# A change to a kernel

A Trainium2 kernel in Tile. Each change is traced through the code before it is run; then its result is given, and at the end why.

## The inputs

From the reference program:

~~~python
D_MODEL = 1024
BATCH = 1
SEQ = 256
DEPTH = 1
CHUNK = 64
D_A = D_MODEL
CONV_A_WIDTH = 31
D_B = D_MODEL
CONV_B_WIDTH = 3
D_C = D_MODEL
POOL_WINDOWS = (2, 4, 8, 16)
N_POOL_GROUPS = len(POOL_WINDOWS)
GROUP_C = D_C // N_POOL_GROUPS
N_BRANCHES = 3
IN_COLS = 2 * D_A + 3 * D_B + D_C + N_BRANCHES * D_MODEL
N_EXPERTS = 16
N_EXPERT_GROUPS = 4
EXPERTS_PER_GROUP = N_EXPERTS // N_EXPERT_GROUPS
TOP_K = 2
D_EXPERT = D_MODEL // 2
LN_EPS = 1e-5
DEEPNORM_ALPHA = (2 * DEPTH) ** 0.25
DEEPNORM_BETA = (8 * DEPTH) ** -0.25
kernel_name = "hybrid_conv_pool_gated_moe_trunk"
_drawn_inputs = setup_inputs
def setup_inputs(seed: int = 0) -> dict:
    key = jax.random.key(seed)
    ks = jax.random.split(key, 24)
    f32 = jnp.float32
    def nrm(k, shape, scale):
        return jax.random.normal(k, shape, f32) * scale
    L = DEPTH
    return {
        "x": nrm(ks[0], (BATCH, SEQ, D_MODEL), 1.0),
        "w_in": nrm(ks[1], (L, D_MODEL, IN_COLS), D_MODEL ** -0.5),
        "b_in": nrm(ks[2], (L, IN_COLS), 0.01),
        "conv_a_w": nrm(ks[3], (L, CONV_A_WIDTH, D_A), CONV_A_WIDTH ** -0.5),
        "conv_a_b": nrm(ks[4], (L, D_A), 0.01),
        "ln_a_g": 1.0 + nrm(ks[5], (L, D_A), 0.01),
        "ln_a_b": nrm(ks[6], (L, D_A), 0.01),
        "w_a_out": nrm(ks[7], (L, D_A, D_MODEL), D_A ** -0.5 * DEEPNORM_BETA),
        "conv_b_w": nrm(ks[8], (L, CONV_B_WIDTH, D_B), CONV_B_WIDTH ** -0.5),
        "w_b_out": nrm(ks[9], (L, D_B, D_MODEL), D_B ** -0.5 * DEEPNORM_BETA),
        "w_c_group": nrm(ks[10], (L, N_POOL_GROUPS, GROUP_C, GROUP_C), GROUP_C ** -0.5 * DEEPNORM_BETA),
        "c_scale": 1.0 + nrm(ks[11], (L, D_C), 0.01),
        "w_o": nrm(ks[12], (L, D_MODEL, D_MODEL), D_MODEL ** -0.5 * DEEPNORM_BETA),
        "b_o": nrm(ks[13], (L, D_MODEL), 0.01),
        "ln1_g": 1.0 + nrm(ks[14], (L, D_MODEL), 0.01),
        "ln1_b": nrm(ks[15], (L, D_MODEL), 0.01),
        "w_router": nrm(ks[16], (D_MODEL, N_EXPERTS), D_MODEL ** -0.5),
        "b_router": nrm(ks[17], (N_EXPERTS,), 0.01),
        "w_exp_gate": nrm(ks[18], (L, N_EXPERTS, D_MODEL, D_EXPERT), D_MODEL ** -0.5),
        "w_exp_up": nrm(ks[19], (L, N_EXPERTS, D_MODEL, D_EXPERT), D_MODEL ** -0.5),
        "w_exp_down": nrm(ks[20], (L, N_EXPERTS, D_EXPERT, D_MODEL), D_EXPERT ** -0.5 * DEEPNORM_BETA),
        "ln2_g": 1.0 + nrm(ks[21], (L, D_MODEL), 0.01),
        "ln2_b": nrm(ks[22], (L, D_MODEL), 0.01),
    }
def setup_inputs(seed=0):
    import zlib
    import numpy as np
    out = dict(_drawn_inputs(seed))
    spreads = {}
    factors = {'b_in': 4.28,
     'conv_a_b': 4.279,
     'ln_a_g': 8.0,
     'ln_a_b': 8.0,
     'c_scale': 8.0,
     'b_o': 3.445,
     'ln1_g': 3.01,
     'ln2_g': 5.504,
     'ln2_b': 5.652}
    for name, (base, spread) in spreads.items():
        noise = np.random.default_rng([zlib.crc32(name.encode()), seed]).standard_normal(out[name].shape)
        drawn = base * np.exp(spread * noise) if base else spread * noise
        out[name] = __import__('jax').numpy.asarray(drawn.astype(out[name].dtype))
    for name, factor in factors.items():
        out[name] = (out[name] * factor).astype(out[name].dtype)
    return out
~~~

## The kernel

This version passes the check below.

~~~python
from contextlib import ExitStack
import numpy as np
import concourse.bass as bass
import concourse.tile as tile
from concourse import mybir
from concourse._compat import with_exitstack
F32 = mybir.dt.float32
F32R = mybir.dt.float32r
BF = mybir.dt.bfloat16
I32 = mybir.dt.int32
AF = mybir.ActivationFunctionType
OP = mybir.AluOpType
AX = mybir.AxisListType
PSUM = bass.MemoryType.PSUM
T = 256
D = 1024
KT = 8
NE = 16
F = 512
CAP = 64
TAPS = 31
WIN = (2, 4, 8, 16)
ALPHA = 2.0 ** 0.25
EPS = 1e-5
PB, PCW, PCB, PLG, PLB, PBW, PCS, PRT = 0, 72, 320, 328, 336, 344, 368, 376
NPAR = 504
MIX = ([("A", i) for i in range(8)] + [("C", g) for g in range(4)]
       + [c for p in range(4) for c in (("X", 2 * p), ("X", 2 * p + 1), ("B", p))]
       + [("WC", 0)]
       + [c for p in range(4) for c in (("G1", p), ("G2", p), ("WB", p))]
       + [("G0", p) for p in range(4)]
       + [("WA", 0), ("WA", 1), ("WO", 0), ("WA", 2), ("WA", 3), ("WO", 1), ("WO", 2), ("WO", 3)])
EXP = []
for _e in range(NE + 1):
    if _e < NE:
        EXP += [("EG", _e, 0), ("EG", _e, 1), ("EU", _e, 0), ("EU", _e, 1)]
    if _e > 0:
        EXP += [("ED", _e - 1, 0), ("ED", _e - 1, 1)]
CHUNKS = MIX + EXP
NM = len(MIX)
def layout(i):
    w_in, wa, wb, wo = i["w_in"][0], i["w_a_out"][0], i["w_b_out"][0], i["w_o"][0]
    wc, eg, eu, ed = i["w_c_group"][0], i["w_exp_gate"][0], i["w_exp_up"][0], i["w_exp_down"][0]
    def cols(w, *starts):
        return np.stack([w[:, s:s + 128].reshape(KT, 128, 128).transpose(1, 0, 2) for s in starts], 1)
    def chunk(c):
        k, n = c[0], c[1]
        if k == "A":
            return cols(w_in, 128 * n, 1024 + 128 * n)
        if k == "C":
            return cols(w_in, 5120 + 256 * n, 5248 + 256 * n)
        if k == "X":
            return cols(w_in, 3072 + 128 * n, 4096 + 128 * n)
        if k == "B":
            return cols(w_in, 2048 + 256 * n, 2176 + 256 * n)
        if k in ("G0", "G1", "G2"):
            s = 6144 + 1024 * int(k[1]) + 256 * n
            return cols(w_in, s, s + 128)
        if k == "WA":
            return cols(wa, 256 * n, 256 * n + 128)
        if k == "WB":
            return cols(wb, 256 * n, 256 * n + 128)
        if k == "WC":
            return wc.reshape(4, 2, 128, 2, 128).transpose(2, 0, 3, 1, 4)
        if k == "WO":
            return wo[256 * n:256 * n + 256].reshape(2, 128, D).transpose(1, 0, 2)
        if k == "EG" or k == "EU":
            return (eg if k == "EG" else eu)[n][512 * c[2]:512 * c[2] + 512].reshape(4, 128, F).transpose(1, 0, 2)
        return ed[n][:, 512 * c[2]:512 * c[2] + 512].reshape(4, 128, 512).transpose(1, 0, 2)
    w = np.empty((len(CHUNKS), 128, 2048), np.float32)
    for j, c in enumerate(CHUNKS):
        w[j] = chunk(c).reshape(128, 2048)
    x = i["x"][0]
    par = np.concatenate(
        [i["b_in"][0].reshape(72, 128).T,
         i["conv_a_w"][0].reshape(TAPS, 8, 128).transpose(2, 1, 0).reshape(128, 8 * TAPS),
         i["conv_a_b"][0].reshape(8, 128).T, i["ln_a_g"][0].reshape(8, 128).T, i["ln_a_b"][0].reshape(8, 128).T,
         i["conv_b_w"][0].reshape(3, 8, 128).transpose(2, 1, 0).reshape(128, 24),
         i["c_scale"][0].reshape(8, 128).T,
         i["w_router"].reshape(8, 128, 16).transpose(1, 0, 2).reshape(128, 128)], 1)
    rows = np.concatenate([i["b_o"][0], i["ln1_g"][0], i["ln1_b"][0], i["ln2_g"][0], i["ln2_b"][0],
                           i["b_router"]])[None]
    a = {"w": w, "xt": x.T.reshape(KT, 128, T).transpose(1, 0, 2), "x": x, "par": par, "rows": rows}
    return {k: np.ascontiguousarray(np.asarray(v, np.float32)) for k, v in a.items()}
OUTS = {"out": (T, D)}
@with_exitstack
def body(ctx, tc, w, xt, x, par, rows, out, dbg=None):
    nc = tc.nc
    V, S, G, PE = nc.vector, nc.scalar, nc.gpsimd, nc.tensor
    const = ctx.enter_context(tc.tile_pool(name="const", bufs=1))
    big = ctx.enter_context(tc.tile_pool(name="big", bufs=1))
    tmp = ctx.enter_context(tc.tile_pool(name="tmp", bufs=1))
    ps = ctx.enter_context(tc.tile_pool(name="ps", bufs=1, space=PSUM))
    ctx.enter_context(tc.manual_schedule())
    nm = [0]
    def slot(tag, shape, dt=F32):
        nm[0] += 1
        return big.tile(shape, dt, name=f"{tag}_{nm[0]}", tag=tag)
    def t2k(shape, dt=F32, tag="t2k", bufs=7):
        nm[0] += 1
        return tmp.tile(shape, dt, name=f"{tag}_{nm[0]}", tag=tag, bufs=bufs)
    def bank(tag="pj", shape=(128, 2, 256)):
        nm[0] += 1
        return ps.tile(list(shape), F32, name=f"{tag}_{nm[0]}", tag=tag, bufs=4)
    raw, HI, LO, tags = {}, {}, {}, {}
    free, nxt, hold = [], [0], [0]
    def give(*names):
        free.extend(names)
        while len(free) > hold[0] and nxt[0] < len(CHUNKS):
            j = nxt[0]
            tags[j] = free.pop(0)
            raw[j] = slot(tags[j], [128, 2048])
            if j < 1:
                nc.sync.dma_start(raw[j][:, :1024], w[j, :, :1024])
                nc.sync.dma_start(raw[j][:, 1024:], w[j, :, 1024:])
            else:
                nc.sync.dma_start(raw[j], w[j])
            nxt[0] += 1
    def convert(j, cut):
        if j >= len(CHUNKS):
            return
        r = raw.pop(j)
        h = HI[j] = slot(f"H{j % 3}", [128, 2048], F32R)
        l = LO[j] = slot(f"L{j % 3}", [128, 2048], F32R)
        for a in (0, 1024):
            S.activation(h[:, a:a + 1024], r[:, a:a + 1024], AF.Copy)
        if cut:
            G.tensor_tensor(l[:, :cut], r[:, :cut], h[:, :cut].bitcast(F32), op=OP.subtract)
        if cut < 2048:
            V.tensor_tensor(l[:, cut:], r[:, cut:], h[:, cut:].bitcast(F32), op=OP.subtract)
        give(tags[j])
    XF = slot("YH", [128, KT, T])
    nc.sync.dma_start(XF[:, :4], xt[:, :4])
    P = const.tile([128, NPAR], F32, name="par")
    nc.scalar.dma_start(P, par)
    def col(base, i):
        return P[:, base + i:base + i + 1]
    give("R0")
    nc.sync.dma_start(XF[:, 4:], xt[:, 4:])
    give("R1", "R2", "R3", "R4")
    jp = const.tile([128, 128], I32, name="jp")
    G.iota(jp, pattern=[[1, 128]], base=0, channel_multiplier=-1)
    ident = const.tile([128, 128], F32, name="ident")
    V.tensor_scalar(ident, jp, 0.0, None, op0=OP.is_equal)
    ones = const.tile([128, 128], F32, name="ones")
    G.memset(ones, 1.0 / D)
    epsc = const.tile([128, 1], F32, name="epsc")
    G.memset(epsc, EPS)
    mhalf = const.tile([128, 1], F32, name="mhalf")
    G.memset(mhalf, -0.5)
    tri = const.tile([128, 128], BF, name="tri")
    V.tensor_scalar(tri, jp, 0.0, None, op0=OP.is_ge)
    oneb = const.tile([128, 128], BF, name="oneb")
    G.memset(oneb, 1.0)
    slotn = const.tile([128, CAP], F32, name="slotn")
    G.iota(slotn, pattern=[[1, CAP]], base=1, channel_multiplier=0, allow_small_or_imprecise_dtypes=True)
    g4 = const.tile([128, 8], F32, name="g4")
    G.iota(g4[:, :4], pattern=[[-1, 4]], base=4, channel_multiplier=0, allow_small_or_imprecise_dtypes=True)
    G.iota(g4[:, 4:], pattern=[[1, 4]], base=0, channel_multiplier=0, allow_small_or_imprecise_dtypes=True)
    rc = const.tile([128, 4, 16], F32, name="rc")
    G.iota(rc[:, 0], pattern=[[1, 16]], base=1, channel_multiplier=0, allow_small_or_imprecise_dtypes=True)
    V.reciprocal(rc[:, 3], rc[:, 0])
    for g in range(4):
        V.tensor_scalar(rc[:, g], rc[:, 3], float(WIN[g]), None, op0=OP.mult)
    UB = []
    for n in range(2):
        u = const.tile([128, 2 + T], F32, name=f"ub{n}")
        G.memset(u[:, :2], 0.0)
        UB.append(u)
    UP = slot("UP", [128, KT, T + TAPS - 1])
    G.memset(UP[:, :, :TAPS - 1], 0.0)
    CP = slot("M", [128, 4, 2, 15 + T])
    G.memset(CP[:, :, :, :15], 0.0)
    XH, XL = slot("XH", [128, KT, T], F32R), slot("XL", [128, KT, T], F32R)
    def halves(dh, dl, src, eng):
        S.activation(dh, src, AF.Copy)
        eng.tensor_tensor(dl, src, dh.bitcast(F32), op=OP.subtract)
    h0, l0 = HI[0], LO[0] = slot("H0", [128, 2048], F32R), slot("L0", [128, 2048], F32R)
    halves(XH[:, :4], XL[:, :4], XF[:, :4], V)
    halves(h0[:, :1024], l0[:, :1024], raw[0][:, :1024], G)
    halves(XH[:, 4:], XL[:, 4:], XF[:, 4:], V)
    halves(h0[:, 1024:], l0[:, 1024:], raw[0][:, 1024:], V)
    raw.pop(0)
    give(tags[0])
    convert(1, 1024)
    AC = slot("AC", [128, KT, T])
    later = {"V": [], "G": []}
    def put(eng, cost, f):
        later[eng].append((cost, f))
    def drain(eng, budget):
        while later[eng] and budget > 0.2:
            cost, f = later[eng].pop(0)
            budget -= cost
            f()
    def proj(j, ah, al, nk=KT, js=2, k0=0):
        p = bank()
        h, l = HI.pop(j), LO.pop(j)
        for c in range(js):
            n = 0
            for k in range(nk):
                o = (c * nk + k) * 128
                for m in (ah, al):
                    PE.matmul(p[:, c], h[:, o:o + 128], m[:, k0 + k], start=(n == 0), stop=False)
                    n += 1
            for k in range(nk):
                o = (c * nk + k) * 128
                n += 1
                PE.matmul(p[:, c], l[:, o:o + 128], ah[:, k0 + k], start=False, stop=(n == 3 * nk))
        return p
    ssum = [None]
    CA = {}
    def conv_tap(i, k):
        src = UP[:, i, k:k + T]
        wk = P[:, PCW + i * TAPS + k:PCW + i * TAPS + k + 1]
        if k == 0:
            CA[i] = bank("z", (128, T))
            V.tensor_scalar(CA[i], src, wk, col(PCB, i), op0=OP.mult, op1=OP.add)
        else:
            ca = CA[i]
            V.scalar_tensor_tensor(AC[:, i] if k == TAPS - 1 else ca, src, wk, ca, op0=OP.mult, op1=OP.add)
        if k == TAPS - 1 and i == 1:
            ssum[0] = t2k([128, T], tag="ssum", bufs=1)
            put("G", 0.6, lambda: G.tensor_tensor(ssum[0], AC[:, 0], AC[:, 1], op=OP.add))
        elif k == TAPS - 1 and i:
            put("G", 0.6, lambda: G.tensor_tensor(ssum[0], ssum[0], AC[:, i], op=OP.add))
    def ev_A(i, p):
        sg = t2k([128, T])
        S.activation(sg, p[:, 1], AF.Sigmoid, bias=col(PB, 8 + i))
        V.scalar_tensor_tensor(UP[:, i, TAPS - 1:], p[:, 0], col(PB, i), sg, op0=OP.add, op1=OP.mult)
        if i % 2:
            for k in range(TAPS):
                for n in (i - 1, i):
                    put("V", 0.4, lambda n=n, k=k: conv_tap(n, k))
    PH, PL = slot("PH", [128, KT, T], F32R), slot("PL", [128, KT, T], F32R)
    def ev_C(g, p):
        c = CP[:, g]
        for n in range(2):
            S.activation(c[:, n, 15:], p[:, n], AF.Identity, bias=col(PB, 40 + 2 * g + n))
        cur, step, wd = c, 1, WIN[g]
        st = {"c": c, "n": 1}
        def add(lev):
            nx = slot(("AL", "AH")[lev % 2], [128, 2, 15 + T])
            n, cur = st["n"], st["c"]
            lo = 2 * n - 1
            G.tensor_tensor(nx[:, :, lo:], cur[:, :, lo:], cur[:, :, lo - n:15 + T - n], op=OP.add)
            st["c"], st["n"] = nx, 2 * n
        def mean():
            cur = st["c"]
            G.tensor_tensor(cur[:, :, 15:15 + wd - 1], cur[:, :, 15:15 + wd - 1],
                            rc[:, g:g + 1, :wd - 1].to_broadcast([128, 2, wd - 1]), op=OP.mult)
            at(blk[0] + 1, lambda: minus(cur))
        def minus(cur):
            pl = t2k([128, 2, T])
            V.scalar_tensor_tensor(pl, cur[:, :, 15:], 1.0 / wd, c[:, :, 15:], op0=OP.mult, op1=OP.subtract)
            S.activation(PH[:, 2 * g:2 * g + 2], pl, AF.Copy)
            put("G", 1.2, lambda: G.tensor_tensor(PL[:, 2 * g:2 * g + 2], pl,
                                                  PH[:, 2 * g:2 * g + 2].bitcast(F32), op=OP.subtract))
        for lev in range(g + 1):
            put("G", 1.25, lambda lev=lev: add(lev))
        put("G", 10, mean)
    yconv = {}
    Y = {}
    def ev_X(i, p):
        if i == 0:
            Y["h"], Y["l"] = slot("YH", [128, KT, T], F32R), slot("YL", [128, KT, T], F32R)
        cc = t2k([128, T])
        S.activation(cc, p[:, 0], AF.Identity, bias=col(PB, 24 + i))
        u = UB[i % 2]
        V.scalar_tensor_tensor(u[:, 2:], p[:, 1], col(PB, 32 + i), cc, op0=OP.add, op1=OP.mult)
        if i % 2 == 0:
            yconv[i // 2] = t2k([128, 2, T])
        y = yconv[i // 2][:, i % 2]
        V.tensor_scalar(y, u[:, :T], col(PBW, 3 * i), None, op0=OP.mult)
        for k in (1, 2):
            V.scalar_tensor_tensor(y, u[:, k:k + T], col(PBW, 3 * i + k), y, op0=OP.mult, op1=OP.add)
    def ev_B(q, p):
        y = yconv.pop(q)
        for n in range(2):
            V.scalar_tensor_tensor(y[:, n], p[:, n], col(PB, 16 + 2 * q + n), y[:, n], op0=OP.add, op1=OP.mult)
        halves(Y["h"][:, 2 * q:2 * q + 2], Y["l"][:, 2 * q:2 * q + 2], y, G)
    MS = {}
    def wc_block(j):
        M = MS["m"] = slot("M", [128, KT, T])
        h, l = HI.pop(j), LO.pop(j)
        for g in range(4):
            p = bank()
            for c in range(2):
                n = 0
                for ws, m in ((h, PH), (h, PL), (l, PH)):
                    for k in range(2):
                        o = ((g * 2 + c) * 2 + k) * 128
                        PE.matmul(p[:, c], ws[:, o:o + 128], m[:, 2 * g + k], start=(n == 0), stop=(n == 5))
                        n += 1
            for c in range(2):
                S.activation(M[:, 2 * g + c], p[:, c], AF.Copy, scale=col(PCS, 2 * g + c))
    sig = {}
    def gate(b, q, p):
        if b == 0:
            if q == 0:
                sig["0"] = slot("PL", [128, KT, T])
            s = sig[b, q] = sig["0"][:, 2 * q:2 * q + 2]
        else:
            s = sig[b, q] = t2k([128, 2, T])
        for n in range(2):
            S.activation(s[:, n], p[:, n], AF.Sigmoid, bias=col(PB, 48 + 8 * b + 2 * q + n))
    def ev_WB(q, p):
        t = t2k([128, 2, T])
        m = MS["m"][:, 2 * q:2 * q + 2]
        G.tensor_tensor(m, m, sig[2, q], op=OP.mult)
        V.tensor_tensor(t, p, sig[1, q], op=OP.mult)
        G.tensor_tensor(m, m, t, op=OP.add)
    def ln_a(j):
        pm = bank()
        PE.matmul(pm[:, 0], ones, ssum[0], start=True, stop=True)
        sq = slot("PH", [128, KT, T])
        st = {}
        def center():
            mu = t2k([128, T])
            S.activation(mu, pm[:, 0], AF.Copy)
            for h in (slice(0, 4), slice(4, 8)):
                V.tensor_tensor(AC[:, h], AC[:, h], mu[:, None, :].to_broadcast([128, 4, T]), op=OP.subtract)
                S.activation(sq[:, h], AC[:, h], AF.Square)
        def squares():
            sv = t2k([128, T])
            V.tensor_reduce(sv, sq.rearrange("p i t -> p t i"), axis=AX.X, op=OP.add)
            st["sv"] = sv
        def var():
            pv = bank()
            PE.matmul(pv[:, 0], ones, st["sv"], start=True, stop=True)
            st["pv"] = pv
        def rstd():
            sd, var, r = t2k([128, T]), t2k([128, T]), t2k([128, T])
            V.tensor_scalar(var, st["pv"][:, 0], EPS, None, op0=OP.add)
            S.activation(sd, var, AF.Sqrt)
            V.reciprocal(r, sd)
            V.tensor_tensor(sd, r, r, op=OP.mult)
            V.scalar_tensor_tensor(sd, var, -0.5, sd, op0=OP.mult, op1=OP.mult)
            V.scalar_tensor_tensor(r, sd, 1.5, r, op0=OP.add, op1=OP.mult)
            A["h"], A["l"] = slot("AH", [128, KT, T], F32R), slot("AL", [128, KT, T], F32R)
            V.tensor_tensor(AC, AC, r[:, None, :].to_broadcast([128, KT, T]), op=OP.mult)
        def swish(i):
            s, z = t2k([128, T]), t2k([128, T])
            S.activation(s, AC[:, i], AF.Sigmoid, bias=col(PLB, i), scale=col(PLG, i))
            V.tensor_scalar(z, AC[:, i], col(PLG, i), col(PLB, i), op0=OP.mult, op1=OP.add)
            V.tensor_tensor(z, z, s, op=OP.mult)
            halves(A["h"][:, i], A["l"][:, i], z, G)
        at(j, center)
        at(j + 1, squares)
        at(j + 1, var, True)
        at(j + 2, rstd)
        for i in range(KT):
            at(j + 2 + i // 4, lambda i=i: swish(i), True)
    A = {}
    MM = {}
    def ev_WA(q, p):
        if q == 0:
            MM["h"], MM["l"] = slot("YH", [128, KT, T], F32R), slot("YL", [128, KT, T], F32R)
        t = t2k([128, 2, T])
        m = MS["m"][:, 2 * q:2 * q + 2]
        V.tensor_tensor(t, p, sig[0, q], op=OP.mult)
        V.tensor_tensor(m, m, t, op=OP.add)
        halves(MM["h"][:, 2 * q:2 * q + 2], MM["l"][:, 2 * q:2 * q + 2], m, V)
    Z = {}
    def wo_block(j, q, ts=(0, 1)):
        h, l = HI[j], LO[j]
        for t in ts:
            for half in range(2):
                if q == 0:
                    Z[t, half] = bank("z", (128, 512))
                z = Z[t, half]
                n = 0
                for ms, ws in (("h", h), ("l", h), ("h", l)):
                    for k in range(2):
                        PE.matmul(z, MM[ms][:, 2 * q + k, t * 128:t * 128 + 128],
                                  ws[:, k * 1024 + half * 512:k * 1024 + half * 512 + 512],
                                  start=(q == 0 and n == 0), stop=(q == 3 and n == 5))
                        n += 1
    done = None
    CUT = 1280
    LNA = 32
    extra, blk = {}, [0]
    def at(j, f, after=False):
        extra.setdefault((j, after), []).append(f)
    COST = {"A": .45, "C": .7, "X": 1.3, "B": .9, "WB": .7, "WA": 1.3}
    R1 = {}
    def load_res():
        R1["x"] = slot("UP", [128, 2, D])
        nc.sync.dma_start(R1["x"], x.rearrange("(t p) d -> p t d", p=128))
        R1["bo"] = slot("AC", [128, 2, D])
        nc.sync.dma_start(R1["bo"][:, 0], rows[:, :D].to_broadcast([128, D]))
        R1["ln"] = slot("PH", [128, 2, D])
        nc.sync.dma_start(R1["ln"], rows[:, D:3 * D].to_broadcast([128, 2 * D]).rearrange("p (a d) -> p a d", a=2))
        R1["br"] = const.tile([128, NE], F32, name="br")
        nc.sync.dma_start(R1["br"], rows[:, 5 * D:5 * D + NE].to_broadcast([128, NE]))
    def residual(t):
        V.scalar_tensor_tensor(R1["x"][:, t], R1["x"][:, t], ALPHA, R1["bo"][:, 0], op0=OP.mult, op1=OP.add)
    cost = 0
    for j, c in enumerate(MIX):
        kind, n = c
        blk[0] = j
        if j + 1 < NM:
            convert(j + 2, CUT)
        if done:
            done()
            done = None
        for f in extra.pop((j, False), ()):
            f()
        cost = 0
        if kind == "WC":
            wc_block(j)
        elif kind == "WO":
            if n < 2:
                wo_block(j, n)
            elif n == 3:
                for t in range(2):
                    wo_block(j - 1, 2, (t,))
                    wo_block(j, 3, (t,))
        else:
            ah, al = {"WA": lambda: (A["h"], A["l"]), "WB": lambda: (Y["h"], Y["l"])}.get(kind, lambda: (XH, XL))()
            p = proj(j, ah, al)
            f = {"A": ev_A, "C": ev_C, "X": ev_X, "B": ev_B, "WA": ev_WA, "WB": ev_WB}.get(kind)
            done = (lambda f=f, n=n, p=p: f(n, p)) if f else (lambda b=int(kind[1]), n=n, p=p: gate(b, n, p))
            cost = COST.get(kind, 0)
        for f in extra.pop((j, True), ()):
            f()
        drain("V", 5.0 - (2048 - CUT) * 1.04e-3 - cost)
        drain("G", 5.0 - CUT * 2.2e-3)
        if j == LNA:
            drain("V", 1000)
            drain("G", 1000)
            at(j + 1, lambda: ln_a(LNA + 2), True)
        if j == LNA + 6:
            load_res()
            at(j + 3, lambda: residual(0), True)
            at(j + 4, lambda: residual(1), True)
    sm = ctx.enter_context(tc.tile_pool(name="sm", bufs=1))
    def small(shape, dt=F32):
        nm[0] += 1
        return sm.tile(shape, dt, name=f"sm_{nm[0]}")
    def norm(z, g, b):
        st, mv, r = small([128, 2, 6]), small([128, 2]), small([128, 1])
        for h in range(2):
            V.bn_stats(st[:, h], z[:, 512 * h:512 * h + 512])
        V.bn_aggr(mv, st)
        V.tensor_scalar(mv[:, 1:], mv[:, 1:], EPS, None, op0=OP.add)
        G.tensor_tensor(r, mv[:, 1:], mhalf, op=OP.pow)
        V.scalar_tensor_tensor(z, z, mv[:, :1], g, op0=OP.subtract, op1=OP.mult)
        V.scalar_tensor_tensor(z, z, r, b, op0=OP.mult, op1=OP.add)
    X1 = slot("AC", [128, 2, D])
    XH, XL = slot("XH", [128, 2, D], F32R), slot("XL", [128, 2, D], F32R)
    XT = slot("UP", [128, KT, T])
    lg = small([128, 2, NE])
    for t in range(2):
        for h in range(2):
            V.tensor_tensor(X1[:, t, 512 * h:512 * h + 512], Z[t, h], R1["x"][:, t, 512 * h:512 * h + 512], op=OP.add)
        norm(X1[:, t], R1["ln"][:, 0], R1["ln"][:, 1])
    if dbg is not None:
        nc.sync.dma_start(dbg.rearrange("(t p) d -> p t d", p=128), X1)
        return
    give("AH", "AL")
    for t in range(2):
        for h in range(2):
            p = bank("pj", (128, 4, 128))
            for k in range(4):
                PE.transpose(p[:, k], X1[:, t, (4 * h + k) * 128:(4 * h + k + 1) * 128], ident)
            if h:
                V.tensor_copy(XT[:, 4:, t * 128:t * 128 + 128], p)
            else:
                S.activation(XT[:, :4, t * 128:t * 128 + 128], p, AF.Copy)
        p = bank("pj", (128, NE))
        for k in range(KT):
            PE.matmul(p, XT[:, k, t * 128:t * 128 + 128], P[:, PRT + 16 * k:PRT + 16 * k + 16],
                      start=(k == 0), stop=(k == KT - 1))
        V.tensor_tensor(lg[:, t], p, R1["br"], op=OP.add)
    halves(XH[:, 0], XL[:, 0], X1[:, 0], G)
    mx, sm_, pr = small([128, 2]), small([128, 2]), small([128, 2, 4, 4])
    prf = pr.rearrange("p t g e -> p t (g e)")
    V.tensor_reduce(mx, lg, axis=AX.X, op=OP.max)
    V.tensor_tensor(lg, lg, mx[:, :, None].to_broadcast([128, 2, NE]), op=OP.subtract)
    S.activation(lg, lg, AF.Exp)
    V.tensor_reduce(sm_, lg, axis=AX.X, op=OP.add)
    V.reciprocal(sm_, sm_)
    V.tensor_tensor(prf, lg, sm_[:, :, None].to_broadcast([128, 2, NE]), op=OP.mult)
    q8 = pr.rearrange("p t g e -> p (t g) e")
    wins, cmp = small([128, 8, 4]), small([128, 3, 8, 4])
    for s in (1, 2, 3):
        V.tensor_tensor(cmp[:, s - 1, :, :4 - s], q8[:, :, :4 - s], q8[:, :, s:], op=OP.is_ge)
    V.tensor_tensor(wins[:, :, :3], cmp[:, 0, :, :3], g4[:, None, 4:7].to_broadcast([128, 8, 3]), op=OP.add)
    V.memset(wins[:, :, 3:], 3.0)
    V.tensor_tensor(wins[:, :, 1:], wins[:, :, 1:], cmp[:, 0, :, :3], op=OP.subtract)
    for s in (2, 3):
        V.tensor_tensor(wins[:, :, :4 - s], wins[:, :, :4 - s], cmp[:, s - 1, :, :4 - s], op=OP.add)
        V.tensor_tensor(wins[:, :, s:], wins[:, :, s:], cmp[:, s - 1, :, :4 - s], op=OP.subtract)
    top, pt, gs, gm = small([128, 8, 4]), small([128, 8, 4]), small([128, 2, 4]), small([128, 2])
    V.tensor_scalar(top, wins, 1.5, None, op0=OP.is_gt)
    V.tensor_tensor(pt, q8, top, op=OP.mult)
    V.tensor_reduce(gs.rearrange("p t g -> p (t g)"), pt, axis=AX.X, op=OP.add)
    V.tensor_reduce(gm, gs, axis=AX.X, op=OP.max)
    f, fm, best = small([128, 2, 4]), small([128, 2]), small([128, 2, 4])
    V.tensor_tensor(f, gs, gm[:, :, None].to_broadcast([128, 2, 4]), op=OP.is_equal)
    V.tensor_tensor(f, f, g4[:, None, :4].to_broadcast([128, 2, 4]), op=OP.mult)
    V.tensor_reduce(fm, f, axis=AX.X, op=OP.max)
    V.tensor_tensor(best, f, fm[:, :, None].to_broadcast([128, 2, 4]), op=OP.is_equal)
    sel, selb, comb = small([128, 2, NE]), small([128, 2, NE], BF), small([128, 2, NE])
    b8 = best.rearrange("p t g -> p (t g)")[:, :, None].to_broadcast([128, 8, 4])
    def g8(a):
        return a.rearrange("p t (g e) -> p (t g) e", e=4)
    V.tensor_tensor(g8(selb), top, b8, op=OP.mult)
    V.tensor_tensor(g8(sel), top, b8, op=OP.mult)
    pp = bank("pj", (128, 3, NE))
    PE.matmul(pp[:, 0], tri, selb[:, 0], start=True, stop=True)
    PE.matmul(pp[:, 1], oneb, selb[:, 0], start=True, stop=False)
    PE.matmul(pp[:, 1], tri, selb[:, 1], start=False, stop=True)
    PE.matmul(pp[:, 2], oneb, selb[:, 0], start=True, stop=False)
    PE.matmul(pp[:, 2], oneb, selb[:, 1], start=False, stop=True)
    pos = small([128, 2, NE])
    V.tensor_tensor(pos, pp[:, :2], sel, op=OP.mult)
    PS = slot("UP", [128, 2, 2, 4, 2, CAP], F32R)
    def places(q):
        for t in range(2):
            for n in range(2):
                V.tensor_tensor(PS[:, q % 2, t, :, n],
                                pos[:, t, 4 * q:4 * q + 4, None].to_broadcast([128, 4, CAP]),
                                slotn[:, None, :].to_broadcast([128, 4, CAP]), op=OP.is_equal)
    places(0)
    halves(XH[:, 1], XL[:, 1], X1[:, 1], V)
    V.reciprocal(gm, gm)
    V.tensor_tensor(best, best, gm[:, :, None].to_broadcast([128, 2, 4]), op=OP.mult)
    V.tensor_tensor(g8(comb), pt, b8, op=OP.mult)
    rest, cnt, cnti = const.tile([128, 2, NE], F32, name="rest"), small([128, 1]), const.tile([128, 1], I32, name="cnti")
    V.scalar_tensor_tensor(rest, pos, float(CAP), comb, op0=OP.is_gt, op1=OP.mult)
    V.tensor_reduce(cnt, pp[:, 2], axis=AX.X, op=OP.max)
    V.tensor_copy(cnti, cnt)
    RI = [const.tile([128, 160], F32R, name=f"ri{t}") for t in range(2)]
    for t in range(2):
        V.tensor_copy(RI[t][:, :128], ident)
        V.tensor_copy(RI[t][:, 128:144], comb[:, t])
        V.tensor_tensor(RI[t][:, 144:], comb[:, t], RI[t][:, 128:144].bitcast(F32), op=OP.subtract)
    XG = {}
    def gather(q):
        for b in range(2):
            XG[q, b] = slot(("M", "YH")[b], [128, 4, 4, 2, CAP], F32R)
            for k in range(4):
                p = bank("pj", (128, 2, 4, CAP))
                for n, xs in enumerate((XH, XL)):
                    for t in range(2):
                        PE.matmul(p[:, n], xs[:, t, (4 * b + k) * 128:(4 * b + k + 1) * 128],
                                  PS[:, q % 2, t, :, 0], start=(t == 0), stop=(t == 1))
                o = XG[q, b][:, k]
                i = p.rearrange("p h e s -> p e h s")
                if k % 2:
                    V.tensor_copy(o, i)
                else:
                    S.activation(o, i, AF.Copy)
    PTs, CW, GU, HS, YV = {}, {}, {}, {}, {}
    acc = {}
    def slots_t(e):
        p = bank("pj", (128, 2, 160))
        for t in range(2):
            PE.matmul(p[:, t], PS[:, e // 4 % 2, t, e % 4], RI[t], start=True, stop=True)
        PTs[e] = t2k([128, 2, 128], F32R, tag="pt", bufs=3)
        S.activation(PTs[e], p[:, :, :128], AF.Copy)
        CW[e] = t2k([128, 1], tag="cw", bufs=3)
        V.tensor_reduce(CW[e], p[:, :, 128 + e:160:16], axis=AX.XY, op=OP.add)
    def gate_up(j, e, b, p):
        h, l = HI.pop(j), LO.pop(j)
        for n, ws in enumerate((h, l)):
            for k in range(4):
                PE.matmul(p, XG[e // 4, b][:, k, e % 4], ws[:, 512 * k:512 * k + 512],
                          start=(b == 0 and n == 0 and k == 0), stop=(b == 1 and n == 1 and k == 3))
    def ev_gu(e, n, p):
        t = t2k([64, 512])
        S.activation(t, p[64:], AF.Copy)
        GU[e, n] = t2k([64, 512])
        V.tensor_tensor(GU[e, n], p[:64], t, op=OP.add)
    def hidden(e):
        p = bank("pj", (128, 2, 4, 64))
        for n in range(2):
            for k in range(4):
                PE.transpose(p[:, n, k], GU[e, n][:, 128 * k:128 * k + 128], ident[:64, :64])
        s, h = t2k([128, 4, 64]), t2k([128, 4, 64])
        S.activation(s, p[:, 0], AF.Sigmoid)
        V.tensor_tensor(s, p[:, 0], s, op=OP.mult)
        V.tensor_tensor(h, p[:, 1], s, op=OP.mult)
        HS[e] = t2k([128, 4, 2, 64], F32R)
        S.activation(HS[e][:, :, 0], h, AF.Copy)
        V.tensor_tensor(HS[e][:, :, 1], h, HS[e][:, :, 0].bitcast(F32), op=OP.subtract)
    def down(j, e, b):
        h, l = HI.pop(j), LO.pop(j)
        p = bank("pj", (128, 512))
        for n, ws in enumerate((h, l)):
            for k in range(4):
                PE.matmul(p, HS[e][:, k], ws[:, 512 * k:512 * k + 512],
                          start=(n == 0 and k == 0), stop=(n == 1 and k == 3))
        return p
    def ev_down(e, b, p):
        if b == 0:
            YV[e] = slot(("YL", "PL")[e % 2], [128, 2, D], F32R)
        yh, yl = (YV[e][:, n, 512 * b:512 * b + 512] for n in range(2))
        S.activation(yh, p, AF.Copy, scale=CW[e])
        V.scalar_tensor_tensor(yl, p, CW[e], yh.bitcast(F32), op0=OP.mult, op1=OP.subtract)
    def scatter(e):
        for t in range(2):
            for b in range(2):
                if e == 0:
                    acc[t, b] = bank("z", (128, 512))
                for n in range(2):
                    PE.matmul(acc[t, b], PTs[e][:, t], YV[e][:, n, 512 * b:512 * b + 512],
                              start=(e == 0 and n == 0), stop=(e == NE - 1 and n == 1))
    CUT = 768
    convert(NM + 1, CUT)
    gather(0)
    j = NM
    pend = []
    def block(f):
        nonlocal j
        convert(j + 2, CUT)
        for g in pend:
            g()
        pend.clear()
        r = f(j)
        j += 1
        return r
    for e in range(NE + 1):
        if e < NE:
            p = bank()
            p = p.rearrange("p a b -> p (a b)")
            block(lambda j: gate_up(j, e, 0, p))
            block(lambda j: gate_up(j, e, 1, p))
            pend.append(lambda e=e, p=p: ev_gu(e, 0, p))
        if e:
            hidden(e - 1)
        if e < NE:
            p = bank()
            p = p.rearrange("p a b -> p (a b)")
            block(lambda j: gate_up(j, e, 0, p))
            block(lambda j: gate_up(j, e, 1, p))
            pend.append(lambda e=e, p=p: ev_gu(e, 1, p))
            slots_t(e)
            if e % 4 == 1 and e < NE - 4:
                places(e // 4 + 1)
            if e % 4 == 3 and e < NE - 1:
                gather(e // 4 + 1)
        if e:
            for b in range(2):
                p = block(lambda j: down(j, e - 1, b))
                pend.append(lambda e=e, b=b, p=p: ev_down(e - 1, b, p))
        if e > 1:
            scatter(e - 2)
    for g in pend:
        g()
    scatter(NE - 1)
    L2 = slot("PH", [128, 2, D])
    nc.sync.dma_start(L2, rows[:, 3 * D:5 * D].to_broadcast([128, 2 * D]).rearrange("p (a d) -> p a d", a=2))
    for t in range(2):
        for b in range(2):
            s = slice(512 * b, 512 * b + 512)
            V.scalar_tensor_tensor(X1[:, t, s], X1[:, t, s], ALPHA, acc[t, b], op0=OP.mult, op1=OP.add)
    over = nc.values_load(cnti[0:1, 0:1], min_val=0, max_val=T)
    with tc.If(over > CAP):
        xs, xt_ = slot("R1", [128, 2, D]), slot("R2", [128, KT, T])
        V.tensor_tensor(xs, XH.bitcast(F32), XL.bitcast(F32), op=OP.add)
        for t in range(2):
            for h in range(2):
                p = bank("pj", (128, 4, 128))
                for k in range(4):
                    PE.transpose(p[:, k], xs[:, t, (4 * h + k) * 128:(4 * h + k + 1) * 128], ident)
                V.tensor_copy(xt_[:, 4 * h:4 * h + 4, t * 128:t * 128 + 128], p)
        for e in range(NE):
            wt = {}
            for n, (kind, b) in enumerate((k, b) for k in ("EG", "EU", "ED") for b in range(2)):
                wt[kind, b] = slot(("H0", "H1", "H2", "L0", "L1", "L2")[n], [128, 4, 512])
                nc.sync.dma_start(wt[kind, b], w[CHUNKS.index((kind, e, b))].rearrange("p (k f) -> p k f", k=4))
            for t in range(2):
                gu = []
                for kind in ("EG", "EU"):
                    p = bank("pj", (128, 512))
                    for k in range(KT):
                        PE.matmul(p, xt_[:, k, t * 128:t * 128 + 128], wt[kind, k // 4][:, k % 4],
                                  start=(k == 0), stop=(k == KT - 1))
                    gu.append(p)
                h, hT = t2k([128, 512]), t2k([128, 4, 128])
                S.activation(h, gu[0], AF.Sigmoid)
                V.tensor_tensor(h, gu[0], h, op=OP.mult)
                V.tensor_tensor(h, gu[1], h, op=OP.mult)
                V.tensor_scalar(h, h, rest[:, t, e:e + 1], None, op0=OP.mult)
                p = bank("pj", (128, 4, 128))
                for k in range(4):
                    PE.transpose(p[:, k], h[:, 128 * k:128 * k + 128], ident)
                V.tensor_copy(hT, p)
                for b in range(2):
                    p = bank("pj", (128, 512))
                    for k in range(4):
                        PE.matmul(p, hT[:, k], wt["ED", b][:, k], start=(k == 0), stop=(k == 3))
                    V.tensor_tensor(X1[:, t, 512 * b:512 * b + 512], X1[:, t, 512 * b:512 * b + 512], p, op=OP.add)
    for t in range(2):
        norm(X1[:, t], L2[:, 0], L2[:, 1])
        nc.sync.dma_start(out[t * 128:t * 128 + 128], X1[:, t])
def build(nc, arrays, stage=9):
    aps = {n: nc.dram_tensor(n, a.shape, mybir.dt.from_np(a.dtype), kind="ExternalInput").ap()
           for n, a in arrays.items()}
    outs = {n: nc.dram_tensor(n, s, F32, kind="ExternalOutput").ap() for n, s in OUTS.items()}
    with tile.TileContext(nc) as tc:
        body(tc, **aps, **outs, dbg=outs["out"] if stage < 9 else None)
def kernel(**inputs):
    import concourse.bacc as _bacc
    from concourse.bass_utils import run_bass_kernel_spmd as _run
    arrays = layout({k: np.asarray(v) for k, v in inputs.items()})
    nc = _bacc.Bacc("TRN2", target_bir_lowering=False, num_devices=1)
    build(nc, arrays)
    r = _run(nc, [arrays], core_ids=[0])
    return r.results[0]["out"].reshape(1, T, D)
~~~

## The check

Each version is built for the chip and then run in the instruction-level simulator with its race detector on. The run must end, and the outputs must be finite and agree with the reference within bounds. A version can fail by a data race, a semaphore race, a deadlock, NaN or inf, wrong values, a read of memory that it has not written, or a refusal by the build. The simulator fills memory that was never written with NaN and refuses most reads of bytes that still belong to an earlier tile. Tile gives a tile its slot at its first write; tiles of one tag take their slots in the order in which the code first writes them, while other ready work may be reordered; a deadlock over slots is found when the kernel is built. The race detector takes semaphore waits and drains, with what follows from them, as order. Queue order serves between TensorE's matmuls and transposes, except in the row-tile case below; on another engine it does not order a compute instruction's write after an earlier compute instruction's read, whatever the distance. It also counts as data races, when nothing orders them, two engines on one PSUM bank and 32-partition quadrant, reads included; two matmuls from different row tiles of one tiling mode into one bank and quadrant; and two Pool instructions in which different Q7 cores both read or both write the same 16 partitions, the cores being counted from each operand's start partition. A wait on an engine's compute instruction covers its earlier compute instructions. Most reads of SBUF or PSUM bytes last written under another tensor's name are refused, padding included.

## Change 1, to the kernel above

~~~diff
--- before.py
+++ after.py
@@ -22,8 +22,8 @@
 WIN = (2, 4, 8, 16)
 ALPHA = 2.0 ** 0.25
 EPS = 1e-5
-PB, PCW, PCB, PLG, PLB, PBW, PCS, PRT = 0, 72, 320, 328, 336, 344, 368, 376
-NPAR = 504
+PB, PCW, PCB, PLG, PLB, PBW, PCS, PRT, P1G, P1B = 0, 72, 320, 328, 336, 344, 368, 376, 504, 512
+NPAR = 520
 MIX = ([("A", i) for i in range(8)] + [("C", g) for g in range(4)]
        + [c for p in range(4) for c in (("X", 2 * p), ("X", 2 * p + 1), ("B", p))]
        + [("WC", 0)]
@@ -77,7 +77,8 @@
          i["conv_a_b"][0].reshape(8, 128).T, i["ln_a_g"][0].reshape(8, 128).T, i["ln_a_b"][0].reshape(8, 128).T,
          i["conv_b_w"][0].reshape(3, 8, 128).transpose(2, 1, 0).reshape(128, 24),
          i["c_scale"][0].reshape(8, 128).T,
-         i["w_router"].reshape(8, 128, 16).transpose(1, 0, 2).reshape(128, 128)], 1)
+         i["w_router"].reshape(8, 128, 16).transpose(1, 0, 2).reshape(128, 128),
+         i["ln1_g"][0].reshape(8, 128).T, i["ln1_b"][0].reshape(8, 128).T], 1)
     rows = np.concatenate([i["b_o"][0], i["ln1_g"][0], i["ln1_b"][0], i["ln2_g"][0], i["ln2_b"][0],
                            i["b_router"]])[None]
     a = {"w": w, "xt": x.T.reshape(KT, 128, T).transpose(1, 0, 2), "x": x, "par": par, "rows": rows}
@@ -117,7 +118,7 @@
                 nc.sync.dma_start(raw[j], w[j])
             nxt[0] += 1
     def convert(j, cut):
-        if j >= len(CHUNKS):
+        if j >= len(CHUNKS) or j not in raw:
             return
         r = raw.pop(j)
         h = HI[j] = slot(f"H{j % 3}", [128, 2048], F32R)
@@ -394,11 +395,23 @@
         nc.sync.dma_start(R1["br"], rows[:, 5 * D:5 * D + NE].to_broadcast([128, NE]))
     def residual(t):
         V.scalar_tensor_tensor(R1["x"][:, t], R1["x"][:, t], ALPHA, R1["bo"][:, 0], op0=OP.mult, op1=OP.add)
+    RT = {}
+    def router_consts():
+        gw = RT["w"] = const.tile([128, KT, NE], F32, name="gw")
+        wr = P[:, PRT:PRT + 128].rearrange("p (k e) -> p k e", e=NE)
+        V.tensor_tensor(gw, wr, P[:, P1G:P1G + KT, None].to_broadcast([128, KT, NE]), op=OP.mult)
+        bw, bs = t2k([128, KT, NE]), t2k([128, NE])
+        V.tensor_tensor(bw, wr, P[:, P1B:P1B + KT, None].to_broadcast([128, KT, NE]), op=OP.mult)
+        V.tensor_reduce(bs, bw.rearrange("p k e -> p e k"), axis=AX.X, op=OP.add)
+        pb = bank("pj", (128, NE))
+        PE.matmul(pb, ones, bs, start=True, stop=True)
+        RT["b"] = const.tile([128, NE], F32, name="rb")
+        V.scalar_tensor_tensor(RT["b"], pb, float(D), R1["br"], op0=OP.mult, op1=OP.add)
     cost = 0
     for j, c in enumerate(MIX):
         kind, n = c
         blk[0] = j
-        if j + 1 < NM:
+        if j + 2 < NM:
             convert(j + 2, CUT)
         if done:
             done()
@@ -409,12 +422,8 @@
         if kind == "WC":
             wc_block(j)
         elif kind == "WO":
-            if n < 2:
+            if n == 0:
                 wo_block(j, n)
-            elif n == 3:
-                for t in range(2):
-                    wo_block(j - 1, 2, (t,))
-                    wo_block(j, 3, (t,))
         else:
             ah, al = {"WA": lambda: (A["h"], A["l"]), "WB": lambda: (Y["h"], Y["l"])}.get(kind, lambda: (XH, XL))()
             p = proj(j, ah, al)
@@ -431,64 +440,100 @@
             at(j + 1, lambda: ln_a(LNA + 2), True)
         if j == LNA + 6:
             load_res()
+            at(j + 2, router_consts, True)
             at(j + 3, lambda: residual(0), True)
-            at(j + 4, lambda: residual(1), True)
+            at(j + 4, lambda: (residual(1), give("AC")), True)
+        if c == ("G0", 3):
+            give("XH", "XL")
+        if c == ("WA", 3):
+            give("AH", "AL")
+        if c == ("WO", 1):
+            give("PL")
     sm = ctx.enter_context(tc.tile_pool(name="sm", bufs=1))
     def small(shape, dt=F32):
         nm[0] += 1
         return sm.tile(shape, dt, name=f"sm_{nm[0]}")
-    def norm(z, g, b):
-        st, mv, r = small([128, 2, 6]), small([128, 2]), small([128, 1])
-        for h in range(2):
+    wins = small([128, 8, 4])
+    V.tensor_copy(wins, g4[:, None, 4:].to_broadcast([128, 8, 4]))
+    def stats(z, halves=(0, 1), st=None):
+        st = st or small([128, 2, 6])
+        for h in halves:
             V.bn_stats(st[:, h], z[:, 512 * h:512 * h + 512])
+        return st
+    def scale_of(st):
+        mv, r = small([128, 2]), small([128, 1])
         V.bn_aggr(mv, st)
         V.tensor_scalar(mv[:, 1:], mv[:, 1:], EPS, None, op0=OP.add)
         G.tensor_tensor(r, mv[:, 1:], mhalf, op=OP.pow)
-        V.scalar_tensor_tensor(z, z, mv[:, :1], g, op0=OP.subtract, op1=OP.mult)
-        V.scalar_tensor_tensor(z, z, r, b, op0=OP.mult, op1=OP.add)
-    X1 = slot("AC", [128, 2, D])
-    XH, XL = slot("XH", [128, 2, D], F32R), slot("XL", [128, 2, D], F32R)
-    XT = slot("UP", [128, KT, T])
+        return mv[:, :1], r
+    X1 = R1["x"]
     lg = small([128, 2, NE])
-    for t in range(2):
+    XT = {}
+    def norm1(t):
+        z = X1[:, t]
         for h in range(2):
-            V.tensor_tensor(X1[:, t, 512 * h:512 * h + 512], Z[t, h], R1["x"][:, t, 512 * h:512 * h + 512], op=OP.add)
-        norm(X1[:, t], R1["ln"][:, 0], R1["ln"][:, 1])
-    if dbg is not None:
-        nc.sync.dma_start(dbg.rearrange("(t p) d -> p t d", p=128), X1)
-        return
-    give("AH", "AL")
-    for t in range(2):
+            V.tensor_tensor(z[:, 512 * h:512 * h + 512], Z[t, h], z[:, 512 * h:512 * h + 512], op=OP.add)
+        mu, r = scale_of(stats(z))
+        for h in range(2):
+            V.tensor_scalar(z[:, 512 * h:512 * h + 512], z[:, 512 * h:512 * h + 512], mu, r,
+                            op0=OP.subtract, op1=OP.mult)
+    def turn(t):
+        if t == 0:
+            XT["t"] = slot("M", [128, KT, T])
         for h in range(2):
             p = bank("pj", (128, 4, 128))
             for k in range(4):
                 PE.transpose(p[:, k], X1[:, t, (4 * h + k) * 128:(4 * h + k + 1) * 128], ident)
-            if h:
-                V.tensor_copy(XT[:, 4:, t * 128:t * 128 + 128], p)
+            o = XT["t"][:, 4 * h:4 * h + 4, t * 128:t * 128 + 128]
+            if h and t:
+                V.tensor_copy(o, p)
             else:
-                S.activation(XT[:, :4, t * 128:t * 128 + 128], p, AF.Copy)
+                S.activation(o, p, AF.Copy)
+    def affine1(t):
+        z = X1[:, t]
+        V.tensor_tensor(z, z, R1["ln"][:, 0], op=OP.mult)
+        V.tensor_tensor(z, z, R1["ln"][:, 1], op=OP.add)
+    def logits(t):
         p = bank("pj", (128, NE))
         for k in range(KT):
-            PE.matmul(p, XT[:, k, t * 128:t * 128 + 128], P[:, PRT + 16 * k:PRT + 16 * k + 16],
-                      start=(k == 0), stop=(k == KT - 1))
-        V.tensor_tensor(lg[:, t], p, R1["br"], op=OP.add)
+            PE.matmul(p, XT["t"][:, k, t * 128:t * 128 + 128], RT["w"][:, k], start=(k == 0), stop=(k == KT - 1))
+        V.tensor_tensor(lg[:, t], p, RT["b"], op=OP.add)
+    for q in (1, 2, 3):
+        wo_block(NM - 4 + q, q, (0,))
+    dummy = small([128, 1])
+    S.activation(dummy, epsc, AF.Exp)
+    norm1(0)
+    hold[0] = 2
+    wo_block(NM - 3, 1, (1,))
+    convert(NM, 2048)
+    wo_block(NM - 2, 2, (1,))
+    turn(0)
+    affine1(0)
+    wo_block(NM - 1, 3, (1,))
+    XH, XL = slot("YH", [128, 2, D], F32R), slot("YL", [128, 2, D], F32R)
+    norm1(1)
+    logits(0)
+    turn(1)
+    affine1(1)
     halves(XH[:, 0], XL[:, 0], X1[:, 0], G)
+    halves(XH[:, 1], XL[:, 1], X1[:, 1], V)
+    logits(1)
+    give("PH", "UP")
     mx, sm_, pr = small([128, 2]), small([128, 2]), small([128, 2, 4, 4])
     prf = pr.rearrange("p t g e -> p t (g e)")
     V.tensor_reduce(mx, lg, axis=AX.X, op=OP.max)
     V.tensor_tensor(lg, lg, mx[:, :, None].to_broadcast([128, 2, NE]), op=OP.subtract)
     S.activation(lg, lg, AF.Exp)
+    S.activation(dummy, epsc, AF.Sigmoid)
+    convert(NM + 1, 2048)
     V.tensor_reduce(sm_, lg, axis=AX.X, op=OP.add)
     V.reciprocal(sm_, sm_)
     V.tensor_tensor(prf, lg, sm_[:, :, None].to_broadcast([128, 2, NE]), op=OP.mult)
     q8 = pr.rearrange("p t g e -> p (t g) e")
-    wins, cmp = small([128, 8, 4]), small([128, 3, 8, 4])
+    cmp = small([128, 3, 8, 4])
     for s in (1, 2, 3):
         V.tensor_tensor(cmp[:, s - 1, :, :4 - s], q8[:, :, :4 - s], q8[:, :, s:], op=OP.is_ge)
-    V.tensor_tensor(wins[:, :, :3], cmp[:, 0, :, :3], g4[:, None, 4:7].to_broadcast([128, 8, 3]), op=OP.add)
-    V.memset(wins[:, :, 3:], 3.0)
-    V.tensor_tensor(wins[:, :, 1:], wins[:, :, 1:], cmp[:, 0, :, :3], op=OP.subtract)
-    for s in (2, 3):
+    for s in (1, 2, 3):
         V.tensor_tensor(wins[:, :, :4 - s], wins[:, :, :4 - s], cmp[:, s - 1, :, :4 - s], op=OP.add)
         V.tensor_tensor(wins[:, :, s:], wins[:, :, s:], cmp[:, s - 1, :, :4 - s], op=OP.subtract)
     top, pt, gs, gm = small([128, 8, 4]), small([128, 8, 4]), small([128, 2, 4]), small([128, 2])
@@ -501,29 +546,27 @@
     V.tensor_tensor(f, f, g4[:, None, :4].to_broadcast([128, 2, 4]), op=OP.mult)
     V.tensor_reduce(fm, f, axis=AX.X, op=OP.max)
     V.tensor_tensor(best, f, fm[:, :, None].to_broadcast([128, 2, 4]), op=OP.is_equal)
-    sel, selb, comb = small([128, 2, NE]), small([128, 2, NE], BF), small([128, 2, NE])
+    sel, comb = small([128, 2, NE], BF), small([128, 2, NE])
     b8 = best.rearrange("p t g -> p (t g)")[:, :, None].to_broadcast([128, 8, 4])
     def g8(a):
         return a.rearrange("p t (g e) -> p (t g) e", e=4)
-    V.tensor_tensor(g8(selb), top, b8, op=OP.mult)
     V.tensor_tensor(g8(sel), top, b8, op=OP.mult)
     pp = bank("pj", (128, 3, NE))
-    PE.matmul(pp[:, 0], tri, selb[:, 0], start=True, stop=True)
-    PE.matmul(pp[:, 1], oneb, selb[:, 0], start=True, stop=False)
-    PE.matmul(pp[:, 1], tri, selb[:, 1], start=False, stop=True)
-    PE.matmul(pp[:, 2], oneb, selb[:, 0], start=True, stop=False)
-    PE.matmul(pp[:, 2], oneb, selb[:, 1], start=False, stop=True)
+    PE.matmul(pp[:, 0], tri, sel[:, 0], start=True, stop=True)
+    PE.matmul(pp[:, 1], oneb, sel[:, 0], start=True, stop=False)
+    PE.matmul(pp[:, 1], tri, sel[:, 1], start=False, stop=True)
+    PE.matmul(pp[:, 2], oneb, sel[:, 0], start=True, stop=False)
+    PE.matmul(pp[:, 2], oneb, sel[:, 1], start=False, stop=True)
     pos = small([128, 2, NE])
     V.tensor_tensor(pos, pp[:, :2], sel, op=OP.mult)
-    PS = slot("UP", [128, 2, 2, 4, 2, CAP], F32R)
+    PS = slot("M", [128, 2, 2, 4, 2, CAP], F32R)
     def places(q):
-        for t in range(2):
-            for n in range(2):
+        for n in range(2):
+            for t in range(2):
                 V.tensor_tensor(PS[:, q % 2, t, :, n],
                                 pos[:, t, 4 * q:4 * q + 4, None].to_broadcast([128, 4, CAP]),
                                 slotn[:, None, :].to_broadcast([128, 4, CAP]), op=OP.is_equal)
     places(0)
-    halves(XH[:, 1], XL[:, 1], X1[:, 1], V)
     V.reciprocal(gm, gm)
     V.tensor_tensor(best, best, gm[:, :, None].to_broadcast([128, 2, 4]), op=OP.mult)
     V.tensor_tensor(g8(comb), pt, b8, op=OP.mult)
@@ -537,9 +580,11 @@
         V.tensor_copy(RI[t][:, 128:144], comb[:, t])
         V.tensor_tensor(RI[t][:, 144:], comb[:, t], RI[t][:, 128:144].bitcast(F32), op=OP.subtract)
     XG = {}
+    xg_slots = [free.pop(0), free.pop(0)]
+    hold[0] = 0
     def gather(q):
         for b in range(2):
-            XG[q, b] = slot(("M", "YH")[b], [128, 4, 4, 2, CAP], F32R)
+            XG[q, b] = slot(xg_slots[b], [128, 4, 4, 2, CAP], F32R)
             for k in range(4):
                 p = bank("pj", (128, 2, 4, CAP))
                 for n, xs in enumerate((XH, XL)):
@@ -595,7 +640,7 @@
         return p
     def ev_down(e, b, p):
         if b == 0:
-            YV[e] = slot(("YL", "PL")[e % 2], [128, 2, D], F32R)
+            YV[e] = slot(yv_slots[e % 2], [128, 2, D], F32R)
         yh, yl = (YV[e][:, n, 512 * b:512 * b + 512] for n in range(2))
         S.activation(yh, p, AF.Copy, scale=CW[e])
         V.scalar_tensor_tensor(yl, p, CW[e], yh.bitcast(F32), op0=OP.mult, op1=OP.subtract)
@@ -608,8 +653,9 @@
                     PE.matmul(acc[t, b], PTs[e][:, t], YV[e][:, n, 512 * b:512 * b + 512],
                               start=(e == 0 and n == 0), stop=(e == NE - 1 and n == 1))
     CUT = 768
-    convert(NM + 1, CUT)
     gather(0)
+    convert(NM + 2, CUT)
+    hold[0] = 2
     j = NM
     pend = []
     def block(f):
@@ -641,21 +687,37 @@
                 places(e // 4 + 1)
             if e % 4 == 3 and e < NE - 1:
                 gather(e // 4 + 1)
+        if e == 1:
+            yv_slots = [free.pop(0), free.pop(0)]
+            hold[0] = 0
         if e:
             for b in range(2):
                 p = block(lambda j: down(j, e - 1, b))
                 pend.append(lambda e=e, b=b, p=p: ev_down(e - 1, b, p))
         if e > 1:
             scatter(e - 2)
+        if e == NE - 1:
+            L2 = slot(free.pop(0), [128, 2, D])
+            nc.sync.dma_start(L2, rows[:, 3 * D:5 * D].to_broadcast([128, 2 * D]).rearrange("p (a d) -> p a d", a=2))
+            X1 = slot(free.pop(0), [128, 2, D])
+            for t in range(2):
+                V.tensor_tensor(X1[:, t], XH[:, t].bitcast(F32), XL[:, t].bitcast(F32), op=OP.add)
     for g in pend:
         g()
     scatter(NE - 1)
-    L2 = slot("PH", [128, 2, D])
-    nc.sync.dma_start(L2, rows[:, 3 * D:5 * D].to_broadcast([128, 2 * D]).rearrange("p (a d) -> p a d", a=2))
-    for t in range(2):
-        for b in range(2):
+    def norm2(o):
+        sc = [scale_of(st[t]) for t in range(2)]
+        for t in range(2):
+            V.scalar_tensor_tensor(o[:, t], X1[:, t], sc[t][0], L2[:, 0], op0=OP.subtract, op1=OP.mult)
+            V.scalar_tensor_tensor(o[:, t], o[:, t], sc[t][1], L2[:, 1], op0=OP.mult, op1=OP.add)
+            nc.sync.dma_start(out[t * 128:t * 128 + 128], o[:, t])
+    st = {}
+    for b in range(2):
+        for t in range(2):
             s = slice(512 * b, 512 * b + 512)
             V.scalar_tensor_tensor(X1[:, t, s], X1[:, t, s], ALPHA, acc[t, b], op0=OP.mult, op1=OP.add)
+            st[t] = stats(X1[:, t], (b,), st.get(t))
+    norm2(slot("R2", [128, 2, D]))
     over = nc.values_load(cnti[0:1, 0:1], min_val=0, max_val=T)
     with tc.If(over > CAP):
         xs, xt_ = slot("R1", [128, 2, D]), slot("R2", [128, KT, T])
@@ -693,9 +755,9 @@
                     for k in range(4):
                         PE.matmul(p, hT[:, k], wt["ED", b][:, k], start=(k == 0), stop=(k == 3))
                     V.tensor_tensor(X1[:, t, 512 * b:512 * b + 512], X1[:, t, 512 * b:512 * b + 512], p, op=OP.add)
-    for t in range(2):
-        norm(X1[:, t], L2[:, 0], L2[:, 1])
-        nc.sync.dma_start(out[t * 128:t * 128 + 128], X1[:, t])
+        for t in range(2):
+            st[t] = stats(X1[:, t])
+        norm2(slot("R1", [128, 2, D]))
 def build(nc, arrays, stage=9):
     aps = {n: nc.dram_tensor(n, a.shape, mybir.dt.from_np(a.dtype), kind="ExternalInput").ap()
            for n, a in arrays.items()}
~~~

### Trace

1. The hunks in order.
- Constants: P1G, P1B and NPAR 520; `layout` appends ln1_g and ln1_b to `par`.
- `convert` skips a chunk that is not in `raw`.
- `router_consts` adds const tiles `gw` and `rb`, two t2k tiles and one "pj" bank.
- The MIX loop converts only while `j + 2 < NM`. WO1 to WO3 move past the loop. AC, XH, XL, AH, AL and PL go to `give`.
- `norm` becomes `stats`, `scale_of`, `norm1`, `turn`, `affine1` and `logits`. X1 is now `R1["x"]` in UP, XT is in M, and XH/XL are in YH/YL.
- `hold` keeps slots back. `xg_slots`, `yv_slots`, L2 and a second X1 take tags popped from `free`.
- `selb` is dropped and `sel` is bf16; PS moves to M.
- The tail: `norm2(slot("R2", ...))` before the If, and `norm2(slot("R1", ...))` at its end.

2. Parameters. `par` has 376 + 128 = 504 columns, then 8 and 8, so 520 matches NPAR, and P1G = 504, P1B = 512 name the right columns. Logits become z·(g∘W) + b·W + b_router. `ones` holds 1/D and `float(D)` restores the sum. `br` is loaded at j = 38 and read at j = 40. This closes.

3. MIX indices. A 0–7, C 8–11, X/B 12–23, WC 24, G1/G2/WB 25–36, G0 37–40, WA0 41, WA1 42, WO0 43, WA2 44, WA3 45, WO1 46, WO2 47, WO3 48; NM = 49. EXP adds 96, so chunks run 0..144.

4. Are the tags given too early? XH/XL are last read by `proj` of G0 at j = 40 and given at its end. AH/AL are last read by WA3 at 45, given there. PL holds `sig["0"]`, last read by `ev_WA(3)`, which `done()` runs at the top of j = 46; it is given at the end of 46. AC holds `bo`, last read by `residual(1)` in the same lambda, ahead of `give("AC")`. PH and UP are given after `affine1(1)`, both `halves` and both `turn` calls. Each closes in program order.

5. H/L tags. `convert(NM)` writes H1, whose holder is chunk 46; `wo_block(NM - 3, 1, (1,))` stands before it. `convert(50)` writes H2 (chunk 47), after `wo_block(NM - 2, 2, (1,))`. `convert(51)` writes H0 (chunk 48), after `wo_block(NM - 1, 3, (1,))`. These close. YH/YL hold MM until that last block, and the new XH/XL are first written later.

6. Which tag does each raw chunk get? Five slots start, and `convert(k)` loads chunk k+5 into R(k mod 5) up to `convert(42)`, which loads 47 into R2. End of j = 40: 48 in XH, 49 in XL. `convert(43)`: 50 in R3. `convert(44)`: 51 in R4, then AC takes 52. 53 R0, 54 R1, 55 R2, then 56 AH, 57 AL. `convert(48)` frees XH: 58 in XH. PL takes 59.

7. Now `hold[0] = 2`. `convert(49)`: free = [XL]. `give("PH", "UP")`: [XL, PH, UP], so 60 goes in XL. `convert(50)` adds R3 and pops PH for 61, leaving [UP, R3] = `xg_slots`. Hold 0; `convert(51)` puts 62 in R4. Hold 2 again.

8. Expert blocks. j = 49 calls `convert(51)`, which is already popped from `raw` and skipped by the new guard. `convert(52)`, 53 and 54 give AC, R0, R1: AC takes 63. 55 adds R2: R0 takes 64. 56 adds AH: R1 takes 65. 57 adds AL: R2 takes 66. 58 adds XH: AH takes 67. At e = 1 free = [AL, XH] = `yv_slots`, and hold is 0. The first `ev_down` runs in block 58, after that assignment. So no name is undefined.

9. From `convert(59)` on, chunk k+9 takes the tag of chunk k, in a cycle of nine from chunk 59: PL, XL, PH, R4, AC, R0, R1, R2, AH. Chunks are always loaded nine ahead, so the guard never skips a needed one. `convert(135)` loads 144, the last. Later frees stay in `free`.

10. End of e = 15. This iteration starts at j = 49 + 4 + 14·6 = 137 and its blocks are 137..142; block 142 converts 144. So `free` holds tags[136..144]. 136 − 59 = 77 = 8·9 + 5, which is R0; 137 is R1; 138 is R2. Hence `L2 = slot(free.pop(0), ...)` is R0 and `X1 = slot(free.pop(0), ...)` is R1.

11. Does anything later claim R1 while X1 lives? `norm2(slot("R2", [128, 2, D]))` uses R2, whose raw chunk 138 is finished, so that one closes. In the If: `xs, xt_ = slot("R1", [128, 2, D]), slot("R2", [128, KT, T])`, and `V.tensor_tensor(xs, XH.bitcast(F32), XL.bitcast(F32), op=OP.add)` is the first write of the new R1 tile. `big` has `bufs=1`, so this write needs X1 released. X1 still has `V.tensor_tensor(X1[:, t, 512 * b:512 * b + 512], X1...` for every expert, then `stats(X1[:, t])` and `norm2`, all after it. Those updates depend on `xs` through `xt_` and the matmuls. The release therefore waits for instructions that themselves wait for the release.

12. The end of the If repeats it. `norm2(slot("R1", ...))` writes `o[:, t]` while reading `X1[:, t]`; X1 is in R1, so the write needs the release of its own input.

13. Is the count sensitive to an error? X1 would have to land on a tag other than R1 and R2. The cycle order comes from steps 6–8, and rechecking the AC give (j = 38 + 4 = 42, after `convert(44)`) and the PL give (after `convert(48)`) leaves it unchanged. Chunk 137 follows from 65 in R1: 65 + 8·9 = 137. That confirms R1.

14. Could the If being skipped at run time save it? The slot assignment is made when the kernel is built, whatever `over` turns out to be, and the builder finds slot cycles there. So it does not matter that the branch may not be taken.

15. Remaining places. XT in M follows the last read of `MS["m"]` at j = 46; PS in M follows `logits(1)`. `wins` starts at 0..3 and gains or loses each comparison, matching the old sums. `pos` reads PSUM and a bf16 SBUF operand on VectorE, one PSUM input, as the Trainium skill permits. GpSimd reads only SBUF in the new lines. Z[0] is read while TensorE writes Z[1], which lie in different "z" banks. No earlier fault appears.

16. Forecast: the certain fault is R1, handed to X1 by `free.pop(0)` and then claimed by name for `xs` and the last `norm2`. The build should find a slot deadlock on every schedule.

Verdict before the run: it deadlocks (chance of passing: 4 in 100).

### Result

The version deadlocked.

~~~text
DeadlockException: Deadlock detected!
Tile R1_937_6141 (needed by I-6143, InstTensorTensor from kernel.py::724) is waiting for a slot of tag 'R1' of pool 'big' (bufs=1); all of that tag's slots are held by R1_922_6038.
Tile H0_963_6264 (needed by I-6265, InstDMACopy from kernel.py::735) is waiting for a slot of tag 'H0' of pool 'big' (bufs=1); all of that tag's slots are held by H0_943_6168.
If the tiles on a line above must be live at the same time, raise bufs= for their tag or give some of them another tag.
  line 772, in kernel: build(nc, arrays)
  line 765, in build: with tile.TileContext(nc) as tc:
~~~

## Trying a fix

Steps 10 to 12 found this: `R1_937` is `xs` at line 724, and its holder `R1_922` is the second X1. `H0_963`, behind `H0_943`, follows from it. X1 needs a tag that the tail never claims by name; the third left in `free`, AH, is one.

~~~diff
--- before.py
+++ after.py
@@ -700,5 +700,5 @@
             L2 = slot(free.pop(0), [128, 2, D])
             nc.sync.dma_start(L2, rows[:, 3 * D:5 * D].to_broadcast([128, 2 * D]).rearrange("p (a d) -> p a d", a=2))
-            X1 = slot(free.pop(0), [128, 2, D])
+            X1 = slot(free.pop(2), [128, 2, D])
             for t in range(2):
                 V.tensor_tensor(X1[:, t], XH[:, t].bitcast(F32), XL[:, t].bitcast(F32), op=OP.add)
~~~

After L2 takes R0, `free` is R1, R2, AH and so on, so `pop(2)` gives AH, whose chunk 139 is converted in block 137. `xs` and the last `norm2` then follow finished holders of R1, and the H0 line goes with them. No space is added, as AH already has 8 KiB. The remaining risk is a fault that only a simulated run can show, perhaps in the reordered router or the tail. Chance of passing: 85 in 100.

The patched version passed the check.

The pass confirms that X1 in AH breaks the slot cycle and that no second fault shows in this check; the patched version was not run on a chip. The patch cures the fault and gives up no part of the change: the first write of X1 now waits for the last use of raw chunk 139 in AH, where it waited for that of chunk 137 in R1. AH rests on the order of `free`, so a change in the order of the `give` calls means recounting `pop(2)`. Whether the run entered the If is not shown.

## Why change 1 failed

The deciding rule is that a tag with one slot serves a new tile only after the last access to the old one. It comes from `bufs=1` on pool `big` and from the message. A first write that the old tile's last use depends on can never start.

Before the change X1 was in AC and `norm` worked in place, so R1 had only finished raw chunks when `xs` claimed it.

On a chip. The build stops while the instructions are being ordered, so no program exists and nothing reaches a chip.

The trace in hindsight. The forecast of a slot deadlock was right. Step 10 decided it by placing X1 in R1, and steps 11 and 12 followed the claims on that tag. The message settles step 13's doubt about the tag count. Step 12's second claim on R1, by the final `norm2`, is not named in the message and was not run separately; in the patched version that output still uses R1, which X1 no longer holds. Step 14's point that a skipped branch does not help is borne out: the build stopped over slots inside the If.

To carry over. When a long-lived tile's tag comes from a rotating free list, compute which tag it is and search the later code, branches included, for slots claimed by that name, above all where bufs=1 and the new tile's work feeds the old tile's last use.
